# A change to a kernel

A Trainium2 kernel in Tile for eight cores. Each change is traced through the code before it is run; then its result is given, and at the end why.

## The inputs

From the reference program:

~~~python
D_MODEL = 2048
BATCH = 1
SEQ = 256
DEPTH = 2
N_MIXERS = 2
EPS = 1e-6
CONV_WIDTH = 4
SSD_EXPAND = 2
SSD_D_INNER = SSD_EXPAND * D_MODEL
SSD_HEAD_DIM = 64
SSD_HEADS = SSD_D_INNER // SSD_HEAD_DIM
SSD_GROUPS = 8
SSD_HEADS_PER_GROUP = SSD_HEADS // SSD_GROUPS
SSD_D_STATE = 128
SSD_CHUNK = 128
SSD_BC_WIDTH = SSD_GROUPS * SSD_D_STATE
SSD_CONV_DIM = SSD_D_INNER + 2 * SSD_BC_WIDTH
SSD_PROJ = SSD_D_INNER + SSD_CONV_DIM + SSD_HEADS
ML_D_INNER = 2 * D_MODEL
ML_HEADS = 8
ML_V_DIM = ML_D_INNER // ML_HEADS
ML_QK_DIM = ML_V_DIM // 2
ML_QK_WIDTH = 2 * ML_HEADS * ML_QK_DIM
ML_CHUNK = 64
ML_PROJ = ML_QK_WIDTH + 3 * ML_D_INNER + 2 * ML_HEADS
N_SSD = (DEPTH + 1) // 2
N_ML = DEPTH // 2
kernel_name = "hybrid_ssd_mlstm_adaln_trunk"
F32 = jnp.float32
~~~

The reference program's inputs, by name, type and shape, before any split over the cores:

~~~text
x: bfloat16 [1, 256, 2048]
c: bfloat16 [1, 2048]
norm_w: bfloat16 [2, 2048]
ada_w: bfloat16 [2, 2048, 6144]
ada_b: bfloat16 [2, 6144]
ssd_w_in: bfloat16 [1, 2048, 10304]
ssd_conv_w: bfloat16 [1, 4, 6144]
ssd_conv_b: bfloat16 [1, 6144]
ssd_dt_bias: bfloat16 [1, 64]
ssd_a_log: bfloat16 [1, 64]
ssd_d: bfloat16 [1, 64]
ssd_norm_w: bfloat16 [1, 4096]
ssd_w_out: bfloat16 [1, 4096, 2048]
ml_w_in: bfloat16 [1, 2048, 16400]
ml_conv_w: bfloat16 [1, 4, 4096]
ml_conv_b: bfloat16 [1, 4096]
ml_igate_b: bfloat16 [1, 8]
ml_fgate_b: bfloat16 [1, 8]
ml_norm_w: bfloat16 [1, 4096]
ml_w_out: bfloat16 [1, 4096, 2048]
final_norm_w: bfloat16 [2048]
~~~

## The kernel

This version passes the check below. Parts that the changes do not touch are left out, as marked.

~~~python
from concourse import mybir
import concourse.bass as bass
BF = mybir.dt.bfloat16
F32 = mybir.dt.float32
AF = mybir.ActivationFunctionType
ALU = mybir.AluOpType
AX = mybir.AxisListType
ALL = ("core_a", "core_b", "hbm")
GROUPS = [list(range(8))]
EPS = 1e-6
def input_shard_spec():
    return {
        "ssd_w_out": (None, ALL, None),
        "ml_w_out": (None, ALL, None),
        "ssd_norm_w": (None, ALL),
        "ml_norm_w": (None, ALL),
        "ssd_dt_bias": (None, ALL),
        "ssd_a_log": (None, ALL),
        "ssd_d": (None, ALL),
        "ml_igate_b": (None, ALL),
        "ml_fgate_b": (None, ALL),
    }
def kernel(tc, ins, outs):
    nc = tc.nc
    pe, act, dve, pool, sp = nc.tensor, nc.scalar, nc.vector, nc.gpsimd, nc.sync
    ds = bass.ds
    pid = nc.sync.partition_id()
# ... lines 28 to 32 left out
    with stack:
        cst = stack.enter_context(tc.sbuf_pool(name="cst", bufs=1))
        wp = stack.enter_context(tc.sbuf_pool(name="wp", bufs=12))
        psA = stack.enter_context(tc.psum_pool(name="psA", bufs=3))
        psM = stack.enter_context(tc.psum_pool(name="psM", bufs=2))
        psY = stack.enter_context(tc.psum_pool(name="psY", bufs=1))
        psS = stack.enter_context(tc.psum_pool(name="psS", bufs=2))
        def acc_t():
            return psA.tile([128, 4, 128], F32, name="acc")
        def mm_t():
            return psM.tile([128, 512], F32, name="mm")
        def sm_t():
            return psS.tile([128, 512], F32, name="sm")
        def wchunk():
            return wp.tile([128, 16, 256], BF, name="wch")
        def t_(shape, dt, name, tag=None):
            return cst.tile(shape, dt, name=name, tag=tag or name)
        def tt(out, a, b, op):
            return dve.tensor_tensor(out=out, in0=a, in1=b, op=op)
        def sts(out, a, s, op0, b, op1):
            return dve.scalar_tensor_tensor(out=out, in0=a, scalar=s, in1=b, op0=op0, op1=op1)
        ET = mybir.EngineType
        stack.enter_context(tc.manual_schedule(engines={ET.PE, ET.Activation, ET.DVE, ET.SP}))
        identf = t_([128, 128], F32, "identf")
        dve.memset(identf[:], 1.0)
        pool.affine_select(out=identf[:], in_=identf[:], compare_op=ALU.is_equal, fill=0.0, base=0,
                           pattern=[[-1, 128]], channel_multiplier=1)
        onesb = t_([128, 128], BF, "onesb")
        dve.memset(onesb[:], 1.0)
        onesf = t_([128, 128], F32, "onesf")
        dve.memset(onesf[:], 1.0)
        zeror = t_([1, 128], F32, "zeror")
        dve.memset(zeror[:], 0.0)
        tri = t_([128, 256], F32, "tri")
        dve.memset(tri[:], 1.0)
        pool.affine_select(out=tri[:], in_=tri[:], compare_op=ALU.is_ge, fill=0.0, base=0,
                           pattern=[[1, 256]], channel_multiplier=-1)
        negm = t_([128, 128], BF, "negm")
        dve.memset(negm[:], 0.0)
        pool.affine_select(out=negm[:], in_=negm[:], compare_op=ALU.is_ge, fill=-1e30, base=0,
                           pattern=[[1, 128]], channel_multiplier=-1)
        i3 = t_([72, 8], BF, "i3")
# ... lines 75 to 84 left out
        dve.memset(rowsE[:], 0.0)
        aWb = t_([128, 16, 40], BF, "aWb", "xdt")
        dve.memset(aWb[:], 0.0)
        ones8 = t_([8, 256], F32, "ones8", "xa")
        dve.memset(ones8[:], 1.0)
# ... lines 90 to 94 left out
        def ada_bias(l):
            act.dma_start(out=rowsE[0:6, :],
                          in_=ab[l, :, ds(apid * 256, 256)].rearrange("s (j f) -> s j f", f=128))
        tiny = t_([1, 2], F32, "tiny")
        def preload(f):
            act.activation(tiny[0:1, 0:1], nhalf[0:1, 0:1], f)
# ... lines 101 to 109 left out
        def load_ada(l, s, parts=4):
            w = wchunk()
            n = 16 // parts
            for h in range(parts):
                lds.append(sp.dma_start(out=w[:, n * h:n * h + n, :],
                                        in_=ada[l][:, n * h:n * h + n, ds(pid * 256 + s * 2048, 256)]))
            return w
        w_sc0 = load_ada(0, 1)
        w_sh0 = load_ada(0, 0)
        sp.dma_start(out=xt[1][:], in_=xv[:, 1, :])
        pool.dma_start(out=rows[16:32, :], in_=ins["ssd_conv_w"][0, :, ds(gpid * 512, 512)].rearrange("k (j f) -> k j f", f=128))
        cwb = ins["ssd_conv_w"][0, :, 4096:6144].rearrange("k (b c) -> b k c", b=2)
        pool.dma_start(out=rows[32:40, :], in_=cwb[:, :, ds(gpid * 128, 128)])
        pool.dma_start(out=rows[40:42, :], in_=ins["ssd_conv_b"][0, 4096:6144].rearrange("(b c) -> b c", b=2)[:, ds(gpid * 128, 128)])
        pool.dma_start(out=rows[42:46, :], in_=ins["ssd_norm_w"].rearrange("l (j f) -> (l j) f", f=128))
        xo = t_([32, 2048], BF, "xo", "eBB")
        def dep(inst, on, sync, reason):
            nm = lambda x: getattr(x, "ins", x)
            tc.add_manual_dep(nm(inst), nm(on).name, mybir.DependencyInfo(
                mybir.DependencyClass.Sync if sync else mybir.DependencyClass.NoSync, mybir.DependencyReason.DATA), reason=reason)
        Wi = ins["ssd_w_in"][0].rearrange("(k p) c -> p k c", p=128)
        Wm = ins["ml_w_in"][0].rearrange("(k p) c -> p k c", p=128)
        def load_cols(W, off, stride):
            w = wchunk()
            for h in range(4):
                lds.append(sp.dma_start(out=w[:, 4 * h:4 * h + 4, :], in_=W[:, 4 * h:4 * h + 4, ds(pid * stride + off, 256)]))
            return w
        i0 = len(lds)
        w_x = [load_cols(Wi, 4096, 512)]
        w_dt = t_([128, 16, 8], BF, "w_dt")
        sp.dma_start(out=w_dt[:], in_=Wi[:, :, ds(pid * 8 + 10240, 8)])
        w_x.append(load_cols(Wi, 4096 + 256, 512))
        ident = t_([128, 128], BF, "ident")
        dve.tensor_copy(ident[:], identf[:])
        def gemv(ps, off, w):
            for j in range(2):
                for k in range(16):
                    o = 2 * (off + j)
                    pe.matmul(ps[:, o:o + 2], w[:, k, j * 128:(j + 1) * 128], c2[:, k, :], start=(k == 0), stop=(k == 15))
        def exchange(dst, src, stream, **kw):
            with tc.collective(replica_groups=GROUPS, shared_outs=[dst], sems=1, stream=stream) as cc:
                inc = cc.remote_dma_broadcast_einops(dst, src, remote_sem=cc.sems[0], **kw)
                cc.wait_inc(cc.sems[0], inc, acquire=[dst])
                return cc.last_trigger
        def fold2(out, ps, n, bias):
            v = ps[:, 0:2 * n].rearrange("p (c two) -> p c two", two=2)
            tt(out, v[:, :, 0], bias, ALU.add)
            tt(out, out, v[:, :, 1], ALU.add)
        powx = []
        ssx = t_([128, 2], F32, "ssx")
# ... lines 160 to 163 left out
        def colscale(out, col, n=128):
            dg = t_([128, 128], F32, "dg")
            dve.tensor_scalar(out=dg[0:n, 0:n], in0=identf[0:n, 0:n], scalar1=col, scalar2=None, op0=ALU.mult)
            pe.matmul(out, onesf[0:n, :], dg[0:n, 0:n], start=True, stop=True)
        def x_square(h):
            junk = t_([128, 2048], BF, "junk", ("eAA", "eAB")[h])
            act.activation(junk[:], xt[h][:], AF.Square, accum_out=ssx[:, h:h + 1])
        def x_rstd(h):
            dve.tensor_scalar(out=ssx[:, h:h + 1], in0=ssx[:, h:h + 1], scalar1=1.0 / 2048, scalar2=EPS, op0=ALU.mult, op1=ALU.add)
            powx.append(pool.tensor_tensor(out=rx[:, h:h + 1], in0=ssx[:, h:h + 1], in1=nhalf[:], op=ALU.pow))
        def x_bc_mm(h):
            ps = sm_t()
            colscale(ps[:, 0:128], rx[:, h:h + 1])
            return ps
        def x_bcast(h):
            ps = x_bc_mm(h)
            dve.tensor_copy(rbs[h][:], ps[:, 0:128])
        def x_tr(h, kk, eng=None):
            ev = x_tr_mm(h, kk)
            ev(eng)
        def x_tr_mm(h, kk):
            ps = mm_t() if kk < 2 else acc_t()[:].rearrange("p a b -> p (a b)")
            for k2 in range(4):
                k = 4 * kk + k2
                pe.matmul(ps[:, 128 * k2:128 * k2 + 128], xt[h][:, k * 128:k * 128 + 128], ident[:], start=True, stop=True)
            v = ps[:, 0:512].rearrange("p (a b) -> p a b", a=4)
            o = xTr[:, 4 * kk:4 * kk + 4, 128 * h:128 * h + 128]
            def ev(eng):
                if eng is act:
                    act.copy(o, v)
                else:
                    dve.tensor_copy(o, v)
            return ev
        def x_norm(h, kks=range(4)):
            for kk in kks:
                tt(xnT[h][kk // 2][:, 4 * (kk % 2):4 * (kk % 2) + 4, :], xTr[:, 4 * kk:4 * kk + 4, 128 * h:128 * h + 128],
                   rbs[h][:].unsqueeze(1).to_broadcast([128, 4, 128]), ALU.mult)
        x_tr(0, 0, dve)
        x_tr(0, 1, dve)
        cs = t_([16, 128], F32, "cs")
        act.activation(cs[:], crow[:], AF.Silu)
        x_square(0)
        xev = [x_tr_mm(0, kk) for kk in range(2, 4)]
        ps = sm_t()
        pe.matmul(ps[:, 0:16], cs[:], identf[0:16, 0:16], start=True, stop=True)
        c2 = t_([128, 16, 2], BF, "c2")
        dve.tensor_copy(c2[:, :, 0], ps[:, 0:16])
        tt(c2[:, :, 1], ps[:, 0:16], c2[:, :, 0], ALU.subtract)
        x_rstd(0)
        for ev in xev:
            ev(act)
        act.dma_start(out=brow[0:1, 0:8], in_=ins["ssd_dt_bias"][0:1, :])
        act.dma_start(out=brow[0:1, 8:16], in_=ins["ssd_a_log"][0:1, :])
        act.dma_start(out=brow[0:1, 16:24], in_=ins["ssd_d"][0:1, :])
        act.dma_start(out=brow[0:1, 24:536], in_=ins["ssd_conv_b"][0:1, ds(apid * 512, 512)])
        m0 = t_([128, 4], F32, "m0")
        M0 = t_([128, 8, 4], F32, "M0")
        ps = sm_t()
        pe.matmul(ps[:, 0:16], rowsE[:], ident[0:16, 0:16], start=True, stop=True)
        prm = t_([128, 16], F32, "prm")
        dve.tensor_copy(prm[:], ps[:, 0:16])
        x_bcast(0)
        x_norm(0)
        psm = sm_t()
        gemv(psm, 2, w_sc0)
        gemv(psm, 0, w_sh0)
        fold2(m0[:], psm, 4, prm[:, 0:4])
        sts(m0[:, 2:4], m0[:, 2:4], 1.0, ALU.add, prm[:, 6:8], ALU.mult)
        trig0 = exchange(M0[:], m0[:], "m0", repeat="R p f -> S p R f")
        for p_ in powx:
            dep(trig0, p_, False, "token norms before the exchange")
        dep(lds[i0 + 3], trig0, True, "loads behind the modulation exchange")
        x_square(1)
        xev = [x_tr_mm(1, kk) for kk in range(4)]
        prsT = t_([128, 32], F32, "prs")
        prs = prsT[:]
        hb = t_([128, 8], F32, "hb")
        hcol = t_([8, 2], F32, "hcol")
        dgx = t_([128, 4, 4, 128], BF, "dgx", "dg_c")
        def prs_make():
            ps = sm_t()
            pe.matmul(ps[:, 0:32], rows[0:64, :], ident[0:64, 16:48], start=True, stop=True)
            pe.matmul(ps[:, 32:40], onesb[0:1, :], brow[0:1, 16:24], start=True, stop=True)
            for i in range(2):
                pe.matmul(ps[0:8, 40 + i:41 + i], brow[0:1, 8 * i:8 * i + 8], onesb[0:1, 0:1], start=True, stop=True)
            dve.tensor_copy(prsT[:], ps[:, 0:32])
            dve.tensor_copy(hb[:], ps[:, 32:40])
            dve.tensor_copy(hcol[:], ps[0:8, 40:42])
        def dg_build(js, eng):
            return [eng.tensor_scalar(out=dgx[:, j, k, :], in0=ident[:], scalar1=prs[:, 4 * k + j:4 * k + j + 1], scalar2=None, op0=ALU.mult)
                    for j in js for k in range(4)]
        def warm_up(n):
            warm = psY.tile([128, 4, 128], F32, name="yps")
            for _ in range(n):
                pe.matmul(warm[:], ident[:], negm[:].unsqueeze(1).to_broadcast([128, 4, 128]), start=True, stop=True)
        w_bc = wchunk()
        Wbc = Wi[:, :, 8192:10240].rearrange("p k (b c) -> p k b c", b=2)
        for hf in range(2):
            for b in range(2):
                sp.dma_start(out=w_bc[:, 8 * hf:8 * hf + 8, 128 * b:128 * b + 128], in_=Wbc[:, 8 * hf:8 * hf + 8, b, ds(pid * 128, 128)])
        w_z = [load_cols(Wi, 256 * i, 512) for i in range(2)]
        def load_wout(name):
            Wo = ins[name][0].rearrange("(k p) d -> p k d", p=128)
            res = []
            for i in range(2):
                w = wp.tile([128, 4, 1024], BF, name="wch")
                for h in range(4):
                    lds.append(sp.dma_start(out=w[:, h, :], in_=Wo[:, h, 1024 * i:1024 * i + 1024]))
                res.append(w)
            return res
        w_o1 = load_wout("ssd_w_out")
        w_a1 = [load_ada(0, 2)] + [load_ada(1, s) for s in range(2)]
        iq = len(lds)
        w_q = load_cols(Wm, 0, 256)
        w_k = load_cols(Wm, 2048, 256)
        wgr = t_([128, 16, 16], BF, "wgr")
        sp.dma_start(out=wgr[:], in_=Wm[:, :, 16384:16400])
        w_v = [load_cols(Wm, 4096, 512)]
        iv = len(lds)
        w_v.append(load_cols(Wm, 4096 + 256, 512))
        w_og = [load_cols(Wm, 8192 + 256 * i, 512) for i in range(2)]
        iz = len(lds)
# ... lines 286 to 292 left out
        DI = t_([128, 8, 128], BF, "DI")
        def di_make():
            for h in range(8):
                dve.tensor_scalar(out=DI[:, h, :], in0=ident[:], scalar1=hb[:, h:h + 1], scalar2=None, op0=ALU.mult)
        xres = t_([128, 16, 32], BF, "xres")
        hT = [t_([128, 16, 128], BF, "hT_%d" % h, "hT%d" % h) for h in range(2)]
        def make_h(h, engs, ks=range(16)):
            last = None
            for k in ks:
                eng = engs[k % len(engs)]
                r, j = k // 2, k % 2
                o = hT[h][:, k, :]
                if eng is act:
                    act.activation(o, xnT[h][k // 8][:, k % 8, :], AF.Identity, scale=M0[:, r, 2 + j:3 + j], bias=M0[:, r, j:j + 1])
                else:
                    x_ = eng.tensor_scalar(out=o, in0=xnT[h][k // 8][:, k % 8, :], scalar1=M0[:, r, 2 + j:3 + j],
                                           scalar2=M0[:, r, j:j + 1], op0=ALU.mult, op1=ALU.add)
                    if eng is pool:
                        last = x_
            return last
        aW = t_([128, 16, 8], F32, "aW", "sqo")
        sh2 = t_([128, 16, 2], BF, "sh2")
        HE = [dve, dve, pool, dve, dve, dve, pool, dve, act, dve, dve, pool, dve, act, dve, act]
        make_h(0, HE, range(8))
        x_rstd(1)
        make_h(0, HE, range(8, 16))
        xev[2](act)
        xev[3](act)
        def dt_mm():
            psd = sm_t()
            psc = sm_t()
            for k in range(16):
                pe.matmul(psd[0:40, 0:256], aWb[:, k, :], xTr[:, k, :], start=(k == 0), stop=(k == 15))
            for k in range(16):
                pe.matmul(psc[0:8, 0:2], w_dt[:, k, :], sh2[:, k, :], start=(k == 0), stop=(k == 15))
            return psd, psc
        dtc = t_([8, 1], F32, "dtc")
        dlo = t_([8, 256], F32, "dlo", "rsum")
        dtr = t_([8, 256], F32, "dtr", "cvb")
        avr = t_([8, 256], F32, "avr", "x1_0")
        acs = t_([8, 256], F32, "acs", "x1_1")
        dts = t_([128, 2, 8], F32, "dts")
        amid = t_([8, 256], BF, "amid")
        ares = t_([8, 2, 256], F32, "ares", "cvq")
        na3 = t_([72, 256], BF, "na3", "xb")
        def proj(w, h_of):
            ps = acc_t()
            for j in range(2):
                for k in range(16):
                    pe.matmul(ps[:, j, :], w[:, k, 128 * j:128 * j + 128], h_of(k), start=(k == 0), stop=(k == 15))
            return ps[:, 0:2, :]
        def h1(h):
            return lambda k: hT[h][:, k, :]
        bc = t_([128, 2, 256], BF, "bc")
        xs = t_([128, 2, 512], BF, "xs")
        xdt = t_([128, 2, 512], BF, "xdt")
        gTs = [t_([128, 4, 128], BF, "gT%d" % h) for h in range(2)]
        fbs = [t_([128, 128], F32, "fb%d" % h) for h in range(2)]
        Md = {}
        Ed = {}
        BLK = {"AA": (0, 0), "AB": (0, 1), "BB": (1, 1)}
        def dt_rest(psd, psc):
            act.copy(dlo[:], psd[32:40, 0:256])
            tt(dtc[:], psc[0:8, 0:1], hcol[:, 0:1], ALU.add)
            tt(dtc[:], psc[0:8, 1:2], dtc[:], ALU.add)
            tt(dlo[:], psd[0:8, 0:256], dlo[:], ALU.add)
            for t in range(2):
                tt(dlo[:, 128 * t:128 * t + 128], dlo[:, 128 * t:128 * t + 128], rbs[t][0:8, :], ALU.mult)
            act.activation(dtr[:], dlo[:], AF.Softplus, bias=dtc[:])
            preload(AF.Exp)
        def av_make():
            dve.tensor_scalar(out=avr[:], in0=dtr[:], scalar1=Acol[:], scalar2=-1.0, op0=ALU.mult, op1=ALU.mult)
            dve.tensor_tensor_scan(out=acs[:], data0=ones8[:], data1=avr[:], initial=0.0, op0=ALU.mult, op1=ALU.add)
            dve.tensor_copy(a3[0:8, :], acs[:])
            tt(ares[:, 0, :], acs[:], a3[0:8, :], ALU.subtract)
            dve.tensor_copy(amid[:], ares[:, 0, :])
            dve.tensor_copy(a3[32:40, :], ares[:, 0, :])
            tt(ares[:, 1, :], ares[:, 0, :], amid[:], ALU.subtract)
            dve.tensor_copy(a3[64:72, :], ares[:, 1, :])
            dve.tensor_scalar(out=na3[:], in0=a3[:], scalar1=-1.0, scalar2=None, op0=ALU.mult)
        def dts_make():
            ps = sm_t()
            for t in range(2):
                pe.matmul(ps[:, 8 * t:8 * t + 8], dtr[:, 128 * t:128 * t + 128], identf[0:8, 0:8], start=True, stop=True)
            dve.tensor_copy(dts[:], ps[:, 0:16].rearrange("p (t h) -> p t h", t=2))
        def e_blk(nm):
            sb, tb = BLK[nm]
            E_ = t_([128, 8, 128], F32, "E" + nm, "e" + nm)
            for q in range(2):
                ps = mm_t()
                v = ps[:].rearrange("p (a b) -> p a b", a=4)
                pe.matmul(v, na3[:, 128 * sb:128 * sb + 128], i3[:, 4 * q:4 * q + 4].unsqueeze(2).to_broadcast([72, 4, 128]),
                          start=True, stop=False, skip_group_check=True)
                for i in range(4):
                    h = 4 * q + i
                    pe.matmul(v[:, i, :], i3[:, h:h + 1].to_broadcast([72, 128]), a3[:, 128 * tb:128 * tb + 128],
                              start=False, stop=(i == 3 and sb != tb), skip_group_check=True)
                if sb == tb:
                    pe.matmul(v, ident[:], negm[:].unsqueeze(1).to_broadcast([128, 4, 128]),
                              start=False, stop=True, skip_group_check=True)
                act.activation(E_[:, 4 * q:4 * q + 4, :], v, AF.Exp)
            Ed[nm] = E_
        def xres_make():
            ps = mm_t()
            for k in range(16):
                pe.matmul(ps[:, 32 * k:32 * k + 32], xo[:, 128 * k:128 * k + 128], ident[0:32, 0:32], start=True, stop=True)
            act.copy(xres[:].rearrange("p a b -> p (a b)"), ps[:])
        def rms_col(pcol, extra=None):
            col = t_([128, 1], F32, "rcol")
            if extra is None:
                dve.tensor_scalar(out=col[:], in0=pcol, scalar1=1.0 / 512, scalar2=EPS, op0=ALU.mult, op1=ALU.add)
            else:
                sts(col[:], pcol, 1.0 / 512, ALU.mult, extra, ALU.add)
            pool.tensor_tensor(out=col[:], in0=col[:], in1=nhalf[:], op=ALU.pow)
            return col
        def conv(out, src, t0, w, b, n=128):
            dve.tensor_scalar(out=out[0], in0=src[0][:, t0:t0 + n], scalar1=w[0][0], scalar2=b[0], op0=ALU.mult, op1=ALU.add)
            dve.tensor_scalar(out=out[1], in0=src[1][:, t0:t0 + n], scalar1=w[1][0], scalar2=b[1], op0=ALU.mult, op1=ALU.add)
            for k in range(1, 4):
                for i in range(2):
                    sts(out[i], src[i][:, t0 + k:t0 + k + n], w[i][k], ALU.mult, out[i], ALU.add)
        def s_x(i, h):
            ps = proj(w_x[i], h1(h))
            act.copy(xpre[:, 2 * i:2 * i + 2, 3 + 128 * h:131 + 128 * h], ps)
        def s_xconv(h):
            t0 = 128 * h
            pc = mm_t()
            pe.matmul(pc[:], onesb[0:1, :], brow[0:1, 24:536], start=True, stop=False, skip_group_check=True)
            for j in range(4):
                for k in range(4):
                    pe.matmul(pc[:, 128 * j:128 * j + 128], xpre[:, j, t0 + k:t0 + k + 128], dgx[:, j, k, :],
                              start=False, stop=(j == 3 and k == 3), skip_group_check=True)
            act.activation(xs[:, h, :], pc[:], AF.Silu)
        def s_xdt(h):
            tt(xdt[:, h, :].rearrange("p (h c) -> p h c", h=8), xs[:, h, :].rearrange("p (h c) -> p h c", h=8),
               dts[:, h, :].unsqueeze(2).to_broadcast([128, 8, 64]), ALU.mult)
        def s_bc(h):
            t0 = 128 * h
            ps = proj(w_bc, h1(h))
            act.copy(xpre[:, 4:6, 3 + t0:131 + t0], ps)
        def s_bcconv():
            cv = t_([128, 2, 256], F32, "cvbc", "cvq")
            conv([cv[:, b, :] for b in range(2)], [xpre[:, 4 + b] for b in range(2)], 0,
                 [[prs[:, 16 + 4 * b + k:17 + 4 * b + k] for k in range(4)] for b in range(2)], [prs[:, 24 + b:25 + b] for b in range(2)], 256)
            act.activation(bc[:], cv[:], AF.Silu)
        def s_cb(h, only=None):
            t0 = 128 * h
            for nm in ([only] if only else ["AA"] if h == 0 else ["AB", "BB"]):
                sb = BLK[nm][0]
                pc = mm_t()
                pe.matmul(pc[:, 0:128], bc[:, 0, 128 * sb:128 * sb + 128], bc[:, 1, t0:t0 + 128], start=True, stop=True)
                cb = t_([128, 128], F32, "cb" + nm)
                dve.tensor_copy(cb[:], pc[:, 0:128])
                M = t_([128, 8, 128], BF, "M" + nm)
                for q in range(2):
                    tt(M[:, 4 * q:4 * q + 4, :], Ed[nm][:, 4 * q:4 * q + 4, :], cb[:].unsqueeze(1).to_broadcast([128, 4, 128]), ALU.mult)
                Md[nm] = M
        st = {}
        def s_y(h):
            yps = psY.tile([128, 4, 128], F32, name="yps")
            st["y"] = yps
            for j in range(4):
                for hh in range(2):
                    hd = 2 * j + hh
                    o = yps[64 * hh:64 * hh + 64, j, :]
                    c = slice(64 * hd, 64 * hd + 64)
                    pe.matmul(o, xs[:, h, c], DI[:, hd, :], start=True, stop=False, skip_group_check=True)
# ... lines 460 to 464 left out
        def s_z(i, h):
            if i == 0:
                st["sz%d" % h] = t_([128, 4, 128], F32, "sz%d" % h, ("sz", "n10")[h])
            act.activation(st["sz%d" % h][:, 2 * i:2 * i + 2, :], proj(w_z[i], h1(h)), AF.Silu)
        def s_gate(i, h):
            if i == 0:
                st["sq"] = t_([128, 4, 128], BF, "sq")
                st["pss"] = sm_t()
            sz, sq, pss, yps = st["sz%d" % h], st["sq"], st["pss"], st["y"]
            s = slice(2 * i, 2 * i + 2)
            tt(sz[:, s, :], yps[:, s, :], sz[:, s, :], ALU.mult)
            act.activation(sq[:, s, :], sz[:, s, :], AF.Square)
            tt(gTs[h][:, s, :], sz[:, s, :], prs[:, 26 + 2 * i:28 + 2 * i].unsqueeze(2).to_broadcast([128, 2, 128]), ALU.mult)
        def s_ss(i):
            for j in range(2 * i, 2 * i + 2):
                pe.matmul(st["pss"][:, 0:1], st["sq"][:, j, :], onesb[:, 0:1], start=(j == 0), stop=(j == 3))
        def fscale(extra=None):
            return fscale2(rms_col(st["pss"][:, 0:1], extra))
        def fscale2(col):
            dg = t_([128, 128], F32, "dg")
            dve.tensor_scalar(out=dg[:], in0=identf[:], scalar1=col[:], scalar2=None, op0=ALU.mult)
            return dg
        def fbcast(fb, dg):
            pb = sm_t()
            pe.matmul(pb[:, 0:128], onesf[:], dg[:], start=True, stop=True)
            dve.tensor_copy(fb[:], pb[:, 0:128])
        obfs = {}
        def o_mm(w_o, y, kk):
            ps = acc_t()
            for k2 in range(4):
                k = 4 * kk + k2
                w = w_o[k // 8]
                c = (k % 8) * 128
                for j in range(4):
                    pe.matmul(ps[:, k2, :], w[:, j, c:c + 128], y[:, j, :], start=(j == 0), stop=(j == 3))
            return ps
        def o_ev(ps, fb, kk):
            if kk == 0:
                st["obf"] = t_([128, 8, 16, 16], BF, "obf", "n00")
            tt(st["obf"][:, :, 4 * kk:4 * kk + 4, :].rearrange("p s k t -> p k s t"),
               ps[:].rearrange("p k (s t) -> p k s t", s=8),
               fb[:].rearrange("p (s t) -> p s t", s=8).unsqueeze(1).to_broadcast([128, 4, 8, 16]), ALU.mult)
        def o_send(tag):
            rcv = t_([128, 8, 256], BF, "rcv", "n01")
            st["trig"] = exchange(rcv[:], st["obf"][:].rearrange("p s k t -> p s (k t)"), tag, rearrange="R p S f -> S p R f")
            return rcv
        def o_sum(rcv, tag, on_pe):
            if not on_pe:
                sm = t_([128, 256], F32, "psum_" + tag, "rsum")
                dve.tensor_reduce(out=sm[:], in_=rcv[:].rearrange("p r f -> p f r"), axis=AX.X, op=ALU.add)
                return sm[:]
            ps = mm_t()
            for r in range(8):
                pe.matmul(ps[:, 0:256], ident[:], rcv[:, r, :], start=(r == 0), stop=(r == 7))
            return ps[:, 0:256]
        mg = t_([128, 2], F32, "mg")
        MG = t_([128, 8, 2], F32, "MG")
# ... lines 522 to 528 left out
        def v4(ap):
            return ap.rearrange("p (r j) t -> p r j t", r=8)
        def v3(ap):
            return ap.rearrange("p a b -> p (a b)")
        def mf(M):
            return M.unsqueeze(3).to_broadcast([128, 8, 2, 16])
        def prm2_make():
            ps = sm_t()
            pe.matmul(ps[:, 0:32], rows2[:], ident[0:64, 0:32], start=True, stop=True)
            p2 = t_([128, 32], F32, "prm2")
            dve.tensor_copy(p2[:], ps[:, 0:32])
            return p2
        def mod_gate0():
            ps = sm_t()
            gemv(ps, 0, w_a1[0])
            fold2(mg[:], ps, 2, prm[:, 4:6])
            exchange(MG[:], mg[:], "mg", repeat="R p f -> S p R f")
        def mod_1(i):
            if i == 0:
                st["pm"] = sm_t()
            gemv(st["pm"], 2 * i, w_a1[1 + i])
            if i == 1:
                fold2(m1[:], st["pm"], 4, prm2[:, 0:4])
                sts(m1[:, 2:4], m1[:, 2:4], 1.0, ALU.add, prm[:, 8:10], ALU.mult)
                exchange(M1[:], m1[:], "m1", repeat="R p f -> S p R f")
        def b_x1(h, P1):
            X = x1[h]
            tt(v4(X[:]), P1.rearrange("p (r j t) -> p r j t", r=8, j=2), mf(MG[:]), ALU.mult)
            tt(X[:], X[:], xres[:, :, 16 * h:16 * h + 16], ALU.add)
            sqo = t_([128, 16, 16], BF, "sqo")
            act.activation(sqo[:], X[:], AF.Square)
            st["sqo"] = sqo
        def b_ss():
            pss = sm_t()
            for k in range(16):
                pe.matmul(pss[0:16, 0:1], st["sqo"][:, k, :], onesb[:, 0:1], start=(k == 0), stop=(k == 15))
            col = t_([16, 1], F32, "col16")
            dve.tensor_scalar(out=col[:], in0=pss[0:16, 0:1], scalar1=1.0 / 2048, scalar2=EPS, op0=ALU.mult, op1=ALU.add)
            pool.tensor_tensor(out=col[:], in0=col[:], in1=nhalf[0:16, :], op=ALU.pow)
            st["col"] = col
        def b_h2(h):
            xa = t_([128, 16, 16], F32, "xa")
            pb = sm_t()
            colscale(pb[:, 0:16], st["col"][:], 16)
            tt(xa[:], x1[h][:], pb[:, 0:16].unsqueeze(1).to_broadcast([128, 16, 16]), ALU.mult)
            hown = t_([128, 16, 16], BF, "hown")
            tt(v4(xa[:]), v4(xa[:]), mf(M1[:, :, 2:4]), ALU.mult)
            tt(v4(hown[:]), v4(xa[:]), mf(M1[:, :, 0:2]), ALU.add)
            return exchange(hT2[:, h], v3(hown[:]), "h2%d" % h, repeat="R p f -> S p R f")
        def b_nat(h, engs):
            for k in range(0, 16, 2):
                eng = engs[k // 2 % len(engs)]
                (eng.copy if eng is act else eng.tensor_copy)(
                    hT2n[:, k:k + 2, 128 * h:128 * h + 128].rearrange("p k (r t) -> p k r t", r=8),
                    hT2[:, h, :, 16 * k:16 * k + 32].rearrange("p r (k t) -> p k r t", k=2))
        dg = t_([128, 128], F32, "dg")
        dve.tensor_scalar(out=dg[:], in0=identf[:], scalar1=rx[:, 1:2], scalar2=None, op0=ALU.mult)
        xev[0](dve)
        xev[1](dve)
        s_x(0, 0)
        rb_ps = sm_t()
        pe.matmul(rb_ps[:, 0:128], onesf[:], dg[:], start=True, stop=True)
        dve.tensor_copy(rbs[1][:], rb_ps[:, 0:128])
        x_norm(1)
        prs_make()
        preload(AF.Exp)
        act.activation(Acol[:], hcol[:, 1:2], AF.Exp)
        preload(AF.Softplus)
        ph = make_h(1, [dve, pool, act, dve, pool, act, dve, pool, act, dve, pool, act, dve, dve, act, dve])
        for i_ in dg_build([0, 1], pool):
            dep(i_, ph, False, "h first")
        def late(**kw):
            dep(pool.dma_start(**kw), ph, False, "h first")
        for h in range(2):
            late(out=xo[16 * h:16 * h + 16, :], in_=ins["x"][0, ds(gpid * 16 + 128 * h, 16), :])
        late(out=rows2[0:6, :], in_=ab[1, :, ds(gpid * 256, 256)].rearrange("s (j f) -> s j f", f=128))
        for qk in range(2):
            late(out=rows2[6 + 8 * qk:14 + 8 * qk, :],
                           in_=ins["ml_conv_w"][0, :, ds(gpid * 256 + 2048 * qk, 256)].rearrange("k (j f) -> k j f", f=128))
        mcb = ins["ml_conv_b"][0].rearrange("(q c) -> q c", q=2)
        late(out=rows2[22:26, :], in_=mcb[:, ds(gpid * 256, 256)].rearrange("q (j f) -> q j f", f=128))
        late(out=rows2[26:30, :], in_=ins["ml_norm_w"].rearrange("l (j f) -> (l j) f", f=128))
        gbr = t_([1, 2], BF, "gbr")
        late(out=gbr[0:1, 0:1], in_=ins["ml_igate_b"][0:1, :])
        late(out=gbr[0:1, 1:2], in_=ins["ml_fgate_b"][0:1, :])
        tt(aW[:].rearrange("p (r j) c -> p r j c", j=2), w_dt[:].rearrange("p (r j) c -> p r j c", j=2),
           M0[:, :, 2:4].unsqueeze(3).to_broadcast([128, 8, 2, 8]), ALU.mult)
        dve.tensor_copy(aWb[:, :, 0:8], aW[:])
        tt(aWb[:, :, 32:40], aW[:], aWb[:, :, 0:8], ALU.subtract)
        dve.tensor_copy(sh2[:, :, 0].rearrange("p (r j) -> p r j", j=2), M0[:, :, 0:2])
        tt(sh2[:, :, 1].rearrange("p (r j) -> p r j", j=2), M0[:, :, 0:2], sh2[:, :, 0].rearrange("p (r j) -> p r j", j=2), ALU.subtract)
        s_x(0, 1)
        psd, psc = dt_mm()
        dt_rest(psd, psc)
        s_x(1, 0)
        for b in range(3):
            dve.tensor_copy(i3[32 * b:32 * b + 8, :], ident[32 * b:32 * b + 8, 32 * b:32 * b + 8])
        av_make()
        sel8 = t_([8, 16, 8], BF, "sel8")
        dve.tensor_copy(sel8[:], ident[0:8, 0:8].unsqueeze(1).to_broadcast([8, 16, 8]))
        s_x(1, 1)
        dts_make()
        xres_make()
        dg_build([2, 3], dve)
        s_bc(0)
        e_blk("AA")
        s_bc(1)
        di_make()
        e_blk("AB")
        e_blk("BB")
        preload(AF.Silu)
        s_bcconv()
        s_xconv(0)
        s_z(0, 0)
        s_cb(0)
        s_xdt(0)
        s_xconv(1)
        s_cb(1, "AB")
        s_z(1, 0)
        s_y(0)
        s_gate(0, 0)
# ... lines 650 to 652 left out
        s_ss(1)
        dg = fscale()
        p0 = o_mm(w_o1, gTs[0], 0)
        fbcast(fbs[0], dg)
        o_ev(p0, fbs[0], 0)
        for kk in range(1, 4):
# ... lines 659 to 677 left out
        p0 = o_mm(w_o1, gTs[1], 0)
        dg = fscale2(col)
        b_ss()
        fbcast(fbs[1], dg)
        o_ev(p0, fbs[1], 0)
        p0 = o_mm(w_o1, gTs[1], 1)
# ... lines 684 to 693 left out
        gb = t_([128, 2], F32, "gb")
        ps = sm_t()
        pe.matmul(ps[:, 0:2], onesb[0:1, :], gbr[0:1, :], start=True, stop=True)
        dve.tensor_copy(gb[:], ps[:, 0:2])
        dve.tensor_scalar(out=gb[:, 1:2], in0=gb[:, 1:2], scalar1=-1.0, scalar2=None, op0=ALU.mult)
        gcol = t_([128, 2, 2], F32, "gcol")
        uc = t_([128, 2], F32, "uc")
# ... lines 701 to 703 left out
        EE = {nm: t_([128, 128], F32, "EE" + nm) for nm in BLK}
        PP = {nm: t_([128, 128], BF, "PP" + nm) for nm in BLK}
# ... lines 706 to 713 left out
        def h2(h):
            return lambda k: hT2[:, h, :, 16 * k:16 * k + 16]
        def nms(h):
            return ["AA"] if h == 0 else ["AB", "BB"]
        def m_qk(i, h):
            t0 = 128 * h
            ps = proj((w_q, w_k)[i], h2(h))
            act.copy(qpre[:, 2 * i:2 * i + 2, 3 + t0:131 + t0], ps)
        def m_gates(h):
            t0 = 128 * h
            pg = sm_t()
            for k in range(16):
                pe.matmul(pg[:, 0:2], hT2n[:, k, t0:t0 + 128], wg[:, k, :], start=(k == 0), stop=(k == 15))
            dve.tensor_scalar(out=gcol[:, h, 0:1], in0=pg[:, 0:1], scalar1=gb[:, 0:1], scalar2=None, op0=ALU.add)
            act.activation(gcol[:, h, 1:2], pg[:, 1:2], AF.Softplus, scale=-1.0, bias=gb[:, 1:2])
        def m_scan(h):
            pr = sm_t()
            pe.matmul(pr[0:1, 0:128], gcol[:, h, 1:2], tri[:, 0:128], start=True, stop=False)
            if h:
                pe.matmul(pr[0:1, 0:128], gcol[:, 0, 1:2], onesf[:], start=False, stop=False)
            pe.matmul(pr[0:1, 0:128], gcol[:, h, 0:1], identf[:], start=False, stop=True)
            pe.matmul(pr[0:1, 128:256], gcol[:, h, 1:2], tri[:, 0:128], start=True, stop=(h == 0))
            if h:
                pe.matmul(pr[0:1, 128:256], gcol[:, 0, 1:2], onesf[:], start=False, stop=True)
            pe.matmul(pr[:, 256:257], tri[:, 0:128], gcol[:, h, 1:2], start=True, stop=False)
            if h:
                pe.matmul(pr[:, 256:257], onesf[:], gcol[:, 0, 1:2], start=False, stop=False)
            pe.matmul(pr[:, 256:257], identf[:], gcol[:, h, 0:1], start=False, stop=True)
            dve.tensor_tensor_scan(out=MtA[:, h, :], data0=zeror[:], data1=pr[0:1, 0:128],
                                   initial=(0.0 if h == 0 else MtA[:, 0, 127:128]), op0=ALU.max, op1=ALU.max)
            dve.tensor_copy(uc[:, h:h + 1], pr[:, 256:257])
            dve.tensor_scalar(out=nMt[:, h, :], in0=MtA[:, h, :], scalar1=-1.0, scalar2=None, op0=ALU.mult)
            tt(nFM[:, h, :], pr[0:1, 128:256], MtA[:, h, :], ALU.subtract)
        def m_E(h):
            pE = sm_t()
            for i, nm in enumerate(nms(h)):
                diag = BLK[nm][0] == BLK[nm][1]
                o = pE[:, 128 * i:128 * i + 128]
                pe.matmul(o, onesf[0:1, :], nMt[:, h, :], start=True, stop=not diag, skip_group_check=True)
                if diag:
                    pe.matmul(o, ident[:], negm[:], start=False, stop=True, skip_group_check=True)
            pe.matmul(pE[:, 256:257], nFM[:, h, :], onesf[0:1, 0:1], start=True, stop=True)
            for i, nm in enumerate(nms(h)):
                act.activation(EE[nm][:], pE[:, 128 * i:128 * i + 128], AF.Exp, bias=uc[:, BLK[nm][0]:BLK[nm][0] + 1])
            act.activation(em[:, h:h + 1], pE[:, 256:257], AF.Exp)
        def m_conv(h, ii):
            t0 = 128 * h
            if ii[0] == 0:
                st["cv"] = t_([128, 4, 128], F32, "cvq")
            col = lambda i, k: prm2[:, 6 + 8 * (i // 2) + 2 * k + i % 2:7 + 8 * (i // 2) + 2 * k + i % 2]
            conv([st["cv"][:, i, :] for i in ii], [qpre[:, i] for i in ii], t0,
                 [[col(i, k) for k in range(4)] for i in ii], [prm2[:, 22 + i:23 + i] for i in ii])
        def m_silu(h):
            t0 = 128 * h
            act.activation(qkT[:, :, t0:t0 + 128], st["cv"][:], AF.Silu)
        def m_S(h):
            t0 = 128 * h
            pS = mm_t()
            for i, nm in enumerate(nms(h)):
                sb = BLK[nm][0]
                for j in range(2):
                    pe.matmul(pS[:, 128 * i:128 * i + 128], qkT[:, 2 + j, 128 * sb:128 * sb + 128], qkT[:, j, t0:t0 + 128],
                              start=(j == 0), stop=(j == 1))
            for i, nm in enumerate(nms(h)):
                sts(PP[nm][:], pS[:, 128 * i:128 * i + 128], 1.0 / 16, ALU.mult, EE[nm][:], ALU.mult)
        def m_v(i, h):
            t0 = 128 * h
            ps = acc_t()
            for k in range(16):
                pe.matmul(ps[:, 0:2, :].rearrange("p a b -> p (a b)"), hT2n[:, k, t0:t0 + 128], w_v[i][:, k, :], start=(k == 0), stop=(k == 15))
            act.mul(vb[:, h, 256 * i:256 * i + 256], ps[:, 0:2, :].rearrange("p a b -> p (a b)"), 0.5)
        def m_num(h):
            nm_ = nms(h)
            pd = sm_t()
            for i, nm in enumerate(nm_):
                pe.matmul(pd[:, 0:1], PP[nm][:], onesb[:, 0:1], start=(i == 0), stop=(i == len(nm_) - 1))
            nps = psY.tile([128, 4, 128], F32, name="yps")
# ... lines 791 to 797 left out
            sts(m[:, 0:1], m[:, 0:1], -1.0, ALU.mult, m[:, 0:1], ALU.max)
            tt(m[:, 0:1], m[:, 0:1], em[:, h:h + 1], ALU.max)
            sts(m[:, 1:2], m[:, 0:1], EPS, ALU.mult, m[:, 0:1], ALU.mult)
        def m_om(i, h):
            if i == 0:
                st["og"] = t_([128, 4, 128], F32, "og", "sz")
            act.activation(st["og"][:, 2 * i:2 * i + 2, :], proj(w_og[i], h2(h)), AF.Tanh, scale=0.5)
        def m_o(i, h):
            if i == 0:
                st["gn%d" % h] = t_([128, 4, 128], F32, "gn%d" % h, ("MBB", "eAB")[h])
                st["sq"] = t_([128, 4, 128], BF, "sq")
                st["pss"] = sm_t()
            og, gn, sq = st["og"], st["gn%d" % h], st["sq"]
            s = slice(2 * i, 2 * i + 2)
            sts(v3(og[:, s, :]), v3(og[:, s, :]), 1.0, ALU.add, v3(st["n"][:, s, :]), ALU.mult)
            act.activation(sq[:, s, :], og[:, s, :], AF.Square)
            tt(gn[:, s, :], og[:, s, :], prm2[:, 26 + 2 * i:28 + 2 * i].unsqueeze(2).to_broadcast([128, 2, 128]), ALU.mult)
        def m_z(i, h):
            if i == 0:
                st["szm"] = t_([128, 4, 128], F32, "szm", "eAA")
            s = slice(2 * i, 2 * i + 2)
            ps = proj(w_mz[i], h2(h))
            act.activation(st["szm"][:, s, :], ps, AF.Silu)
            tt(yTs[h][:, s, :], st["gn%d" % h][:, s, :], st["szm"][:, s, :], ALU.mult)
        def mod_2():
            ps = sm_t()
            gemv(ps, 0, w_g1)
            fold2(m2[:], ps, 2, prm2[:, 4:6])
            exchange(M2[:], m2[:], "m2", repeat="R p f -> S p R f")
# ... lines 827 to 829 left out
        def f_x2(h, P2):
            X = t_([128, 16, 16], F32, "x2", "eBB")
            tt(v4(X[:]), P2.rearrange("p (r j t) -> p r j t", r=8, j=2), mf(M2[:]), ALU.mult)
            tt(X[:], X[:], x1[h][:], ALU.add)
            sqf = t_([128, 16, 16], F32, "sqf")
            act.activation(sqf[:], X[:], AF.Square)
# ... lines 836 to 843 left out
            st["ss8"] = ss8
            dve.tensor_copy(ss8[:], ss[:].unsqueeze(2).to_broadcast([128, 16, 8]))
        def f_mm():
            xb = st["xb"]
            pf = mm_t()
            for f in range(2):
                pe.matmul(pf[:, 128 * f:128 * f + 128], xb[:, f].rearrange("p t b -> p (t b)"), ident[:], start=True, stop=True)
            pss = sm_t()
            pe.matmul(pss[:, 0:1], st["ss8"][:].rearrange("p a b -> p (a b)"), onesf[:, 0:1], start=True, stop=True)
            r2 = t_([128, 1], F32, "r2")
            dve.tensor_scalar(out=r2[:], in0=pss[:, 0:1], scalar1=1.0 / 2048, scalar2=EPS, op0=ALU.mult, op1=ALU.add)
            pool.tensor_tensor(out=r2[:], in0=r2[:], in1=nhalf[:], op=ALU.pow)
            fo = t_([128, 256], BF, "fo")
            st["fo"] = fo
            sts(fo[:], pf[:, 0:256], r2[:], ALU.mult, fnw[:], ALU.mult)
        def f_send(h):
            exchange(fin[h][:], st["fo"][:], "fin%d" % h, repeat="R p f -> S p R f")
        def f_out(h):
            for i in range(2):
                (sp, act)[i].dma_start(out=ov[h, :, 4 * i:4 * i + 4, :], in_=fin[h][:, 4 * i:4 * i + 4, :])
# ... lines 864 to 925 left out
        ps = sm_t()
# ... lines 927 to 947 left out
~~~

## The check

Each version is built for the chip and then run in the instruction-level simulator with its race detector on. The run must end, and the outputs must be finite and agree with the reference within bounds. A version can fail by a data race, a semaphore race, a deadlock, NaN or inf, wrong values, a read of memory that it has not written, or a refusal by the build. The simulator fills memory that was never written with NaN and refuses most reads of bytes that still belong to an earlier tile. Tile gives a tile its slot at its first write; tiles of one tag take their slots in the order in which the code first writes them, while other ready work may be reordered; a deadlock over slots is found when the kernel is built.

## Change 1, to the kernel above

~~~diff
--- before.py
+++ after.py
@@ -198,6 +198,10 @@
             for kk in kks:
                 tt(xnT[h][kk // 2][:, 4 * (kk % 2):4 * (kk % 2) + 4, :], xTr[:, 4 * kk:4 * kk + 4, 128 * h:128 * h + 128],
                    rbs[h][:].unsqueeze(1).to_broadcast([128, 4, 128]), ALU.mult)
+        def warm_up(n):
+            warm = psY.tile([128, 4, 128], F32, name="yps")
+            for _ in range(n):
+                pe.matmul(warm[:], ident[:], negm[:].unsqueeze(1).to_broadcast([128, 4, 128]), start=True, stop=True)
         x_tr(0, 0, dve)
         x_tr(0, 1, dve)
         cs = t_([16, 128], F32, "cs")
@@ -234,7 +238,9 @@
             dep(trig0, p_, False, "token norms before the exchange")
         dep(lds[i0 + 3], trig0, True, "loads behind the modulation exchange")
         x_square(1)
+        warm_up(2)
         xev = [x_tr_mm(1, kk) for kk in range(4)]
+        warm_up(1)
         prsT = t_([128, 32], F32, "prs")
         prs = prsT[:]
         hb = t_([128, 8], F32, "hb")
@@ -252,10 +258,6 @@
         def dg_build(js, eng):
             return [eng.tensor_scalar(out=dgx[:, j, k, :], in0=ident[:], scalar1=prs[:, 4 * k + j:4 * k + j + 1], scalar2=None, op0=ALU.mult)
                     for j in js for k in range(4)]
-        def warm_up(n):
-            warm = psY.tile([128, 4, 128], F32, name="yps")
-            for _ in range(n):
-                pe.matmul(warm[:], ident[:], negm[:].unsqueeze(1).to_broadcast([128, 4, 128]), start=True, stop=True)
         w_bc = wchunk()
         Wbc = Wi[:, :, 8192:10240].rearrange("p k (b c) -> p k b c", b=2)
         for hf in range(2):
@@ -320,7 +322,7 @@
         xev[3](act)
         def dt_mm():
             psd = sm_t()
-            psc = sm_t()
+            psc = psd[:, 256:258]
             for k in range(16):
                 pe.matmul(psd[0:40, 0:256], aWb[:, k, :], xTr[:, k, :], start=(k == 0), stop=(k == 15))
             for k in range(16):
@@ -335,11 +337,13 @@
         amid = t_([8, 256], BF, "amid")
         ares = t_([8, 2, 256], F32, "ares", "cvq")
         na3 = t_([72, 256], BF, "na3", "xb")
-        def proj(w, h_of):
+        def proj(w, h_of, mid=None):
             ps = acc_t()
             for j in range(2):
                 for k in range(16):
                     pe.matmul(ps[:, j, :], w[:, k, 128 * j:128 * j + 128], h_of(k), start=(k == 0), stop=(k == 15))
+                if mid is not None and j == 0:
+                    mid()
             return ps[:, 0:2, :]
         def h1(h):
             return lambda k: hT[h][:, k, :]
@@ -411,8 +415,8 @@
             for k in range(1, 4):
                 for i in range(2):
                     sts(out[i], src[i][:, t0 + k:t0 + k + n], w[i][k], ALU.mult, out[i], ALU.add)
-        def s_x(i, h):
-            ps = proj(w_x[i], h1(h))
+        def s_x(i, h, mid=None):
+            ps = proj(w_x[i], h1(h), mid)
             act.copy(xpre[:, 2 * i:2 * i + 2, 3 + 128 * h:131 + 128 * h], ps)
         def s_xconv(h):
             t0 = 128 * h
@@ -585,16 +589,24 @@
         dve.tensor_scalar(out=dg[:], in0=identf[:], scalar1=rx[:, 1:2], scalar2=None, op0=ALU.mult)
         xev[0](dve)
         xev[1](dve)
-        s_x(0, 0)
+        def ptt(out, a, b, op):
+            return pool.tensor_tensor(out=out, in0=a, in1=b, op=op)
+        ptt(aW[:].rearrange("p (r j) c -> p r j c", j=2), w_dt[:].rearrange("p (r j) c -> p r j c", j=2),
+            M0[:, :, 2:4].unsqueeze(3).to_broadcast([128, 8, 2, 8]), ALU.mult)
+        pool.tensor_copy(aWb[:, :, 0:8], aW[:])
+        ptt(aWb[:, :, 32:40], aW[:], aWb[:, :, 0:8], ALU.subtract)
+        pool.tensor_copy(sh2[:, :, 0].rearrange("p (r j) -> p r j", j=2), M0[:, :, 0:2])
+        ptt(sh2[:, :, 1].rearrange("p (r j) -> p r j", j=2), M0[:, :, 0:2], sh2[:, :, 0].rearrange("p (r j) -> p r j", j=2), ALU.subtract)
         rb_ps = sm_t()
-        pe.matmul(rb_ps[:, 0:128], onesf[:], dg[:], start=True, stop=True)
+        s_x(0, 0, lambda: pe.matmul(rb_ps[:, 0:128], onesf[:], dg[:], start=True, stop=True))
         dve.tensor_copy(rbs[1][:], rb_ps[:, 0:128])
         x_norm(1)
+        psd, psc = dt_mm()
+        ph = make_h(1, [act, pool, act, pool, act, pool, act, dve, dve, act, dve, pool, dve, dve, dve, dve])
         prs_make()
         preload(AF.Exp)
         act.activation(Acol[:], hcol[:, 1:2], AF.Exp)
         preload(AF.Softplus)
-        ph = make_h(1, [dve, pool, act, dve, pool, act, dve, pool, act, dve, pool, act, dve, dve, act, dve])
         for i_ in dg_build([0, 1], pool):
             dep(i_, ph, False, "h first")
         def late(**kw):
@@ -611,15 +623,8 @@
         gbr = t_([1, 2], BF, "gbr")
         late(out=gbr[0:1, 0:1], in_=ins["ml_igate_b"][0:1, :])
         late(out=gbr[0:1, 1:2], in_=ins["ml_fgate_b"][0:1, :])
-        tt(aW[:].rearrange("p (r j) c -> p r j c", j=2), w_dt[:].rearrange("p (r j) c -> p r j c", j=2),
-           M0[:, :, 2:4].unsqueeze(3).to_broadcast([128, 8, 2, 8]), ALU.mult)
-        dve.tensor_copy(aWb[:, :, 0:8], aW[:])
-        tt(aWb[:, :, 32:40], aW[:], aWb[:, :, 0:8], ALU.subtract)
-        dve.tensor_copy(sh2[:, :, 0].rearrange("p (r j) -> p r j", j=2), M0[:, :, 0:2])
-        tt(sh2[:, :, 1].rearrange("p (r j) -> p r j", j=2), M0[:, :, 0:2], sh2[:, :, 0].rearrange("p (r j) -> p r j", j=2), ALU.subtract)
+        dt_rest(psd, psc)
         s_x(0, 1)
-        psd, psc = dt_mm()
-        dt_rest(psd, psc)
         s_x(1, 0)
         for b in range(3):
             dve.tensor_copy(i3[32 * b:32 * b + 8, :], ident[32 * b:32 * b + 8, 32 * b:32 * b + 8])
~~~

### Trace

1. The hunks in order.
 - `warm_up` is defined earlier: psY tag "yps", `ident`, `negm`.
 - `warm_up(2)` and `warm_up(1)` are called around `xev = [x_tr_mm(1, kk) ...]`.
 - The old definition is removed.
 - `psc` becomes `psd[:, 256:258]`: one psS bank instead of two.
 - `proj` and `s_x` gain a `mid` callback between j=0 and j=1.
 - The `aW`/`aWb`/`sh2` block moves from DVE to Pool and ahead of `s_x(0, 0)`. The `rb_ps` matmul moves inside `s_x(0, 0)`.
 - `dt_mm` and `make_h(1, ...)` move ahead of `prs_make`, and `make_h(1)` gets a new engine list.
 - `dt_rest` moves ahead of `s_x(0, 1)`. The DVE block is deleted.

2. `warm_up`: is everything bound and written before its first call? `psY` and `pe` are bound at the top. `negm` is set by `dve.memset(negm[:], 0.0)` and Pool's `affine_select`. `ident` is written by `dve.tensor_copy(ident[:], identf[:])` before the definition. Each matmul writes 4*128 = 512 fp32, exactly one 2 KiB bank. The operand `negm[:].unsqueeze(1).to_broadcast([128, 4, 128])` has the form that `e_blk` uses. The values are 0 and -1e30, which are finite in fp32 and never read.

3. Can the warm tiles hold the single psY slot for ever? The first tile is accessed by two matmuls, the second by one, and neither has a reader. The second tile, and later `yps` in `s_y`, wait only for earlier PE writes, and PE runs in written order. No instruction queued behind them is needed for the release. Pool totals stay at 3+2+1+2 = 8 banks. Calls to `warm_up` in unseen lines still find the name bound.

4. `psc` inside `psd`: do the two groups damage each other? The first loop runs k=0..15 into `psd[0:40, 0:256]`, with start at k=0 and stop at k=15. Then 16 matmuls go into `psd[0:8, 256:258]`, with start at k=0. That start clears the written bits of quadrant 0 of the bank. The Trainium skill's PSUM page says only bits are cleared, not data, and the first group has no matmul left to add. Columns 256 and 257 end at byte 1032 of 2048. `psc[0:8, 0:2]` slices an access pattern, as `prs[:, ...]` already does. Values therefore stand.

5. Could the readers of that bank collide? `act.copy(dlo[:], psd[32:40, 0:256])` reads quadrant 1, while `tt(dtc[:], psc[0:8, 0:1], ...)` on DVE reads quadrant 0. The PSUM page calls different quadrants of one bank clean, and Tile also serializes two engines on one bank of a tile. Later, `tt(dlo[:], psd[0:8, 0:256], dlo[:], ...)` waits for ACT's `dlo`. Both readers follow the matmuls by tracked dependences.

6. psS slots, two of them, by first write: `rb_ps` (in `mid`), `psd`, the `prs_make` tile, then the `dts_make` tile. No `sm_t` write lies between `rb_ps = sm_t()` and its matmul. The `prs_make` tile needs `rb_ps` released, which `dve.tensor_copy(rbs[1][:], rb_ps[:, 0:128])` does. In DVE order that copy precedes `x_norm(1)` and the `prs_make` copies. `psd` stays live until `dt_rest`, which needs `hcol` from `prs_make`; `prs_make` takes the other slot, so no cycle arises. Formerly `psd` and `psc` would have occupied both slots, which makes the merge necessary here.

7. `mid`: does the inserted matmul disturb `proj`? Group j=0 has stopped at k=15; `rb_ps` is in a psS bank; j=1 then starts afresh in the acc bank and leaves the j=0 data. The lambda runs immediately, while `dg` still names the tile built from `rx[:, 1:2]`. `dg` needs Pool's pow from `x_rstd(1)`, which does not depend on this PE work. Other callers get `mid=None`.

8. acc slots: `x_tr_mm(1, 2)` and `(1, 3)` take two acc tiles, evacuated by `xev[2](act)` and `xev[3](act)` ahead of this block. `s_x(0, 0)` has the third slot or a freed one. The mm tiles are evacuated by `xev[0](dve)` and `xev[1](dve)`, which still precede DVE's wait on `rb_ps`.

9. Pool block: are the operands legal? `aW`, `w_dt`, `M0`, `aWb` and `sh2` are all SBUF, so the bar on GpSimd in PSUM is not touched. The product is [128, 8, 2, 8], three free dims, as on DVE before. bf16 and fp32 mix in `make_h` on Pool too, and casts on `tensor_copy` are elementwise. The subtraction `aW - aWb[:, :, 0:8]` computes in fp32 by the ordinary path and gives the same residual as DVE did.

10. Pool ordering: Pool is not in `manual_schedule`, so ready work may be reordered. Can `aWb[:, :, 32:40]` be computed before `aWb[:, :, 0:8]`? That is a tracked read after write, and each Q7 core reads only its own partitions. The DVE `memset` of `aWb` precedes by a tracked dependence; columns 8:32 remain zero. `aW` (tag "sqo") and `aWb` (tag "xdt") are first written earlier than before, still ahead of later `sqo` and `xdt` tiles.

11. `dt_mm` earlier: are all inputs ready? `xTr` for h=1 comes from `xev[0..3]`, all written earlier in the code. `w_dt` comes by an SP DMA whose loads wait on `trig0`, the m0 exchange trigger, not on this work. `aWb` and `sh2` need `M0` and `w_dt` only. So PE waits on Pool, and Pool waits on nothing behind `dt_mm` unless the scheduler placed later Pool work first; Pool's `make_h(1)` needs `xnT[1]`, which needs `rb_ps`, issued before `dt_mm`. Pool's `dg_build` needs `prs`, behind `dt_mm` on PE, but it is tied behind `ph`. Could it still precede the `ptt` block? Tile schedules with PE's order known, and `prs` depends through PE's order on `dt_mm`, so a consistent order puts the block first.

12. `make_h(1)`: the list has 16 entries, with Pool at 1, 3, 5 and 11, so `ph` is the k=11 instruction and not None. Every k is written once into `hT[1]`. `xnT[1]` is complete from `x_norm(1)` on DVE beforehand. ACT's share precedes `Acol`, which waits for `hcol` on DVE, after DVE's own share. No loop.

13. `dt_rest`: `rbs[1]`, `hcol`, `psd` and `psc` are all written earlier. ACT preloads Softplus before and Exp after. Tags "rsum" and "cvb" keep their order. `av_make` still follows, with `Acol` ready. `s_x(0, 1)` after it needs `hT[1]` only.

14. Weighing: the riskiest access is `psc` sharing `psd`'s bank. It closes because the `psd` loop ends with `stop=(k == 15)` before `psc` starts, and because the readers are tracked. The next risk is a Pool order stalling PE, closed by the dependences of step 11. Left-out lines (tags and allocations at 75 to 109) are not guessed at. The forecast is that the version passes.

Verdict before the run: it passes the check (chance of passing: 87 in 100).

### Result

The version passed the check.

## Why change 1 passed

A near version deadlocked:

~~~text
concourse.bass_interp.DeadlockException: Deadlock detected!
Tile rcv_1532 (needed by I-1534, InstRemoteDMABroadcastHostgenTriggerAnt from kernel.py::150) is waiting for a slot of tag 'n01' of pool 'cst' (bufs=1); all of that tag's slots are held by rcv_1202.
Tile sm_616 (needed by I-617, InstMatmult from kernel.py::251) is waiting for a slot of tag 'sm' (without tag= or offset=, a tile's tag is its name) of pool 'psS' (bufs=2); all of that tag's slots are held by sm_566, sm_567.
If the tiles on a line above must be live at the same time, raise bufs= for their tag or give some of them another tag.
[cut]
~~~

From that version to this one:

~~~diff
--- before.py
+++ after.py
@@ -323,5 +323,5 @@
         def dt_mm():
             psd = sm_t()
-            psc = sm_t()
+            psc = psd[:, 256:258]
             for k in range(16):
                 pe.matmul(psd[0:40, 0:256], aWb[:, k, :], xTr[:, k, :], start=(k == 0), stop=(k == 15))
~~~

The weak place is psS, with `bufs=2` under one tag, because `dt_mm` now stands before `prs_make` and `dt_rest` after it. `dt_rest` is what frees the `dt_mm` result: it reads `psd` and `psc`. It also adds `hcol[:, 0:1]`, which `prs_make` writes from its own `sm_t()` tile.

`psc = psd[:, 256:258]` keeps this right. `rb_ps` and `psd` take the two slots, `dve.tensor_copy(rbs[1][:], rb_ps[:, 0:128])` gives one back, and `prs_make` uses it.

The near version differs only by `psc = sm_t()`. Its message says sm_616, needed by the matmul I-617, waits while sm_566 and sm_567 hold both slots. By the line numbers of the diffs, line 251 is the first matmul of `prs_make`, so sm_616 is its tile. The numbers 566 and 567 follow each other as the two `sm_t()` calls of `dt_mm` do, and the 32 matmuls of `dt_mm` and the 16 instructions of `make_h` fill 568 to 615, so the holders are `psd` and `psc`. The slots wait for `dt_rest`, and `dt_rest` waits for `hcol`. The rcv_1532 line is likely work stalled behind this.

In the kernel before the change two tiles were safe, because `dt_mm()` and `dt_rest(psd, psc)` stood together after `prs_make()`.

The deciding rule comes from the code's `bufs=2` and the message. Sharing the bank is sound by the PSUM page: a start clears written bits, not data, and the first loop has ended.

The trace in hindsight. The forecast was right, and step 6 decided it: it listed the psS tiles by first write, saw that `psd` lives until `dt_rest` needs `hcol`, and called the merge necessary. The near run bears that out.

Step 10 is false in "are first written earlier than before": this holds for `aW`, but the first write of `aWb` is `dve.memset(aWb[:], 0.0)`, which did not move.

Step 14 gives the left-out lines as "75 to 109"; they are 75 to 84, 90 to 94 and 101 to 109.

Step 11 rested on a guess about the builder's Pool order, "so a consistent order puts the block first". The pass settles that the build found an order; nothing here was run on a chip.

To carry over. When a producer of PSUM tiles is moved ahead of another user of the same tag, count the slots held until its readers run, and check whether those readers need the other user's result.
